# A change to a kernel

A Trainium2 kernel in Tile. Each change is traced through the code before it is run; then its result is given, and at the end why.

## The reference

~~~python
import jax, jax.numpy as jnp
from jax import lax
import numpy as np
D_MODEL = 2048
BATCH = 1
SEQ = 512
DEPTH = 1
CHUNK = 64
N_MIXERS = 2
EPS = 1e-6
SSM_EXPAND = 2
D_INNER = SSM_EXPAND * D_MODEL
SSM_HEADDIM = 64
SSM_HEADS = D_INNER // SSM_HEADDIM
SSM_GROUPS = 8
SSM_HEADS_PER_GROUP = SSM_HEADS // SSM_GROUPS
SSM_STATE = 128
SSM_CONV = 4
SSD_CHUNK = CHUNK
CONV_DIM = D_INNER + 2 * SSM_GROUPS * SSM_STATE
SSM_IN = D_INNER + CONV_DIM + SSM_HEADS
DT_MIN = 1e-3
DT_MAX = 1e-1
POOL_EXPAND = 2
D_POOL = POOL_EXPAND * D_MODEL
POOL_WINDOWS = (2, 4, 8, 16)
POOL_GROUPS = len(POOL_WINDOWS)
POOL_GROUP_DIM = D_POOL // POOL_GROUPS
kernel_name = "hybrid_ssd_multiscale_pool_trunk"
def rmsnorm(x, g):
    xf = x.astype(jnp.float32)
    y = xf * lax.rsqrt(jnp.mean(xf * xf, axis=-1, keepdims=True) + EPS)
    return (y * g.astype(jnp.float32)).astype(x.dtype)
def causal_depthwise_conv(x, w, b):
    k_taps = w.shape[0]
    length = x.shape[1]
    xp = jnp.pad(x, ((0, 0), (k_taps - 1, 0), (0, 0)))
    y = b
    for k in range(k_taps):
        y = y + xp[:, k:k + length] * w[k]
    return y
def ssd_chunked_scan(xdt, a_dt, bm, cm):
    bsz, length, g, r, p = xdt.shape
    n = bm.shape[-1]
    n_chunks = length // SSD_CHUNK
    def to_chunks(t):
        t = t.reshape((bsz, n_chunks, SSD_CHUNK) + t.shape[2:])
        return jnp.moveaxis(t, 1, 0)
    mask = jnp.tril(jnp.ones((SSD_CHUNK, SSD_CHUNK), dtype=bool))[None, :, :, None, None]
    def step(state, inp):
        xc, ac, bc, cc = inp
        cs = jnp.cumsum(ac, axis=1)
        seg = cs[:, :, None] - cs[:, None, :]
        decay = jnp.exp(jnp.where(mask, seg, -jnp.inf))
        cb = jnp.einsum("blgn,bsgn->blsg", cc, bc)
        y_diag = jnp.einsum("blsg,blsgr,bsgrp->blgrp", cb, decay, xc)
        y_off = jnp.einsum("blgn,bgrpn,blgr->blgrp", cc, state, jnp.exp(cs))
        last = cs[:, -1]
        w_in = jnp.exp(last[:, None] - cs)
        new_state = state * jnp.exp(last)[..., None, None] + jnp.einsum(
            "bsgn,bsgr,bsgrp->bgrpn", bc, w_in, xc)
        return new_state, y_diag + y_off
    state0 = jnp.zeros((bsz, g, r, p, n), jnp.float32)
    _, ys = lax.scan(step, state0, (to_chunks(xdt), to_chunks(a_dt), to_chunks(bm), to_chunks(cm)))
    return jnp.moveaxis(ys, 0, 1).reshape(bsz, length, g, r, p)
def ssm_mixer(h, w_in, conv_w, conv_b, dt_bias, a_log, d_skip, norm_g, w_out):
    bsz, length, _ = h.shape
    g, r, p, n = SSM_GROUPS, SSM_HEADS_PER_GROUP, SSM_HEADDIM, SSM_STATE
    proj = h @ w_in
    z = proj[..., :D_INNER]
    xbc = proj[..., D_INNER:D_INNER + CONV_DIM]
    dt = proj[..., D_INNER + CONV_DIM:]
    xbc = jax.nn.silu(causal_depthwise_conv(xbc, conv_w, conv_b)).astype(jnp.float32)
    xs = xbc[..., :D_INNER].reshape(bsz, length, g, r, p)
    bm = xbc[..., D_INNER:D_INNER + g * n].reshape(bsz, length, g, n)
    cm = xbc[..., D_INNER + g * n:].reshape(bsz, length, g, n)
    dt = jax.nn.softplus(dt.astype(jnp.float32) + dt_bias.astype(jnp.float32))
    dt = dt.reshape(bsz, length, g, r)
    a = -jnp.exp(a_log.astype(jnp.float32)).reshape(g, r)
    y = ssd_chunked_scan(xs * dt[..., None], dt * a, bm, cm)
    y = y + d_skip.astype(jnp.float32).reshape(g, r, 1) * xs
    y = y.reshape(bsz, length, D_INNER) * jax.nn.silu(z.astype(jnp.float32))
    y = rmsnorm(y, norm_g)
    return y.astype(h.dtype) @ w_out
def pool_mixer(h, w_in, w_group, scale, w_out):
    bsz, length, _ = h.shape
    proj = h @ w_in
    u = proj[..., :D_POOL].astype(jnp.float32).reshape(bsz, length, POOL_GROUPS, POOL_GROUP_DIM)
    gate = proj[..., D_POOL:].astype(jnp.float32)
    cs = jnp.cumsum(u, axis=1)
    pos = jnp.arange(1, length + 1, dtype=jnp.int32)
    means = []
    for gi, win in enumerate(POOL_WINDOWS):
        c = cs[:, :, gi]
        shifted = jnp.pad(c, ((0, 0), (win, 0), (0, 0)))[:, :length]
        cnt = jnp.minimum(pos, win).astype(jnp.float32)[None, :, None]
        means.append((c - shifted) / cnt)
    mixed = jnp.stack(means, axis=2) - u
    mixed = jnp.einsum("blgc,gcd->blgd", mixed, w_group.astype(jnp.float32))
    mixed = mixed.reshape(bsz, length, D_POOL) * scale.astype(jnp.float32)
    y = mixed * jax.nn.silu(gate)
    return y.astype(h.dtype) @ w_out
def setup_inputs(seed: int = 0) -> dict:
    key = jax.random.key(seed)
    ks = jax.random.split(key, 20)
    n_a = (DEPTH + N_MIXERS - 1) // N_MIXERS
    n_b = DEPTH // N_MIXERS
    f32 = jnp.float32
    x = jax.random.normal(ks[0], (BATCH, SEQ, D_MODEL), f32)
    ln_g = 1.0 + 0.05 * jax.random.normal(ks[1], (DEPTH, D_MODEL), f32)
    final_g = 1.0 + 0.05 * jax.random.normal(ks[2], (D_MODEL,), f32)
    ssm_w_in = jax.random.normal(ks[3], (n_a, D_MODEL, SSM_IN), f32) * D_MODEL ** -0.5
    ssm_conv_w = jax.random.normal(ks[4], (n_a, SSM_CONV, CONV_DIM), f32) * SSM_CONV ** -0.5
    ssm_conv_b = 0.01 * jax.random.normal(ks[5], (n_a, CONV_DIM), f32)
    u_dt = jax.random.uniform(ks[6], (n_a, SSM_HEADS), f32)
    dt0 = jnp.exp(u_dt * (np.log(DT_MAX) - np.log(DT_MIN)) + np.log(DT_MIN))
    ssm_dt_bias = dt0 + jnp.log(-jnp.expm1(-dt0))
    ssm_a_log = jnp.log(jax.random.uniform(ks[7], (n_a, SSM_HEADS), f32, 1.0, 16.0))
    ssm_d = 1.0 + 0.1 * jax.random.normal(ks[8], (n_a, SSM_HEADS), f32)
    ssm_norm_g = 1.0 + 0.05 * jax.random.normal(ks[9], (n_a, D_INNER), f32)
    ssm_w_out = jax.random.normal(ks[10], (n_a, D_INNER, D_MODEL), f32) * D_INNER ** -0.5
    pool_w_in = jax.random.normal(ks[11], (n_b, D_MODEL, 2 * D_POOL), f32) * D_MODEL ** -0.5
    pool_w_group = jax.random.normal(ks[12], (n_b, POOL_GROUPS, POOL_GROUP_DIM, POOL_GROUP_DIM), f32) * POOL_GROUP_DIM ** -0.5
    pool_scale = 1.0 + 0.1 * jax.random.normal(ks[13], (n_b, D_POOL), f32)
    pool_w_out = jax.random.normal(ks[14], (n_b, D_POOL, D_MODEL), f32) * D_POOL ** -0.5
    return {"x": x, "ln_g": ln_g, "final_g": final_g,
            "ssm_w_in": ssm_w_in, "ssm_conv_w": ssm_conv_w, "ssm_conv_b": ssm_conv_b,
            "ssm_dt_bias": ssm_dt_bias, "ssm_a_log": ssm_a_log, "ssm_d": ssm_d,
            "ssm_norm_g": ssm_norm_g, "ssm_w_out": ssm_w_out,
            "pool_w_in": pool_w_in, "pool_w_group": pool_w_group,
            "pool_scale": pool_scale, "pool_w_out": pool_w_out}
def reference(x, ln_g, final_g, ssm_w_in, ssm_conv_w, ssm_conv_b, ssm_dt_bias, ssm_a_log,
              ssm_d, ssm_norm_g, ssm_w_out, pool_w_in, pool_w_group, pool_scale, pool_w_out):
    for i in range(DEPTH):
        j = i // N_MIXERS
        hn = rmsnorm(x, ln_g[i])
        if i % N_MIXERS == 0:
            x = x + ssm_mixer(hn, ssm_w_in[j], ssm_conv_w[j], ssm_conv_b[j], ssm_dt_bias[j],
                              ssm_a_log[j], ssm_d[j], ssm_norm_g[j], ssm_w_out[j])
        else:
            x = x + pool_mixer(hn, pool_w_in[j], pool_w_group[j], pool_scale[j], pool_w_out[j])
    return rmsnorm(x, final_g)
_drawn_inputs = setup_inputs
def setup_inputs(seed=0):
    import zlib
    import numpy as np
    out = dict(_drawn_inputs(seed))
    spreads = {}
    factors = {'ssm_conv_b': 5.767}
    for name, (base, spread) in spreads.items():
        noise = np.random.default_rng([zlib.crc32(name.encode()), seed]).standard_normal(out[name].shape)
        drawn = base * np.exp(spread * noise) if base else spread * noise
        out[name] = __import__('jax').numpy.asarray(drawn.astype(out[name].dtype))
    for name, factor in factors.items():
        out[name] = (out[name] * factor).astype(out[name].dtype)
    return out
~~~

## The kernel

This version passes the check below. Lines that stand in the diff are not repeated here, as marked.

~~~python
from contextlib import ExitStack
import numpy as np
import concourse.bass as bass
import concourse.tile as tile
from concourse import mybir
from concourse._compat import with_exitstack
from concourse.masks import make_identity
F32 = mybir.dt.float32
F32R = mybir.dt.float32r
AF = mybir.ActivationFunctionType
ALU = mybir.AluOpType
P = 128
L = 512
DM = 2048
KT = DM // P
DI = 4096
G = 8
H = 64
HD = 64
NC = L // P
UPG = 4
NU = G * UPG
EPS = 1e-6
@with_exitstack
# ... lines 25 to 35 stand in the diff
    Q.memset(tri, 1.0)
    Q.affine_select(out=tri, in_=tri, compare_op=ALU.is_ge, fill=0.0, base=0,
# ... lines 38 to 151 stand in the diff
        S.activation(t1, t1, AF.Exp, scale=-1.0)
        V.tensor_scalar(out=t2, in0=t1, scalar1=2.0, scalar2=None, op0=ALU.add)
# ... lines 154 to 160 stand in the diff
        V.scalar_tensor_tensor(out=q, in0=q, scalar=1.0, in1=t1, op0=ALU.add, op1=ALU.mult)
        V.tensor_scalar(out=t0, in0=t0, scalar1=0.0, scalar2=None, op0=ALU.max)
        V.scalar_tensor_tensor(out=dt, in0=q, scalar=2.0, in1=t0, op0=ALU.mult, op1=ALU.add)
# ... lines 164 to 186 stand in the diff
                        op0=ALU.mult, op1=ALU.add)
        for k in range(3):
            V.scalar_tensor_tensor(out=ca, in0=xr[:, k:k + L], scalar=convw[:, t, k:k + 1], in1=ca,
                                   op0=ALU.mult, op1=ALU.add)
        o = sp.tile([P, L], F32, name=name, bufs=bufs)
        S.activation(o, ca, AF.Silu)
        return o
    def split(src, shape, name, bufs=1):
        hi = sp.tile(shape, F32R, name=name + "h", bufs=bufs)
        lo = sp.tile(shape, F32R, name=name + "l", bufs=bufs)
        S.copy(out=hi, in_=src)
        V.tensor_tensor(out=lo, in0=src, in1=hi, op=ALU.subtract)
        return hi, lo
    def mm3(o, a, b, sa, sb):
# ... lines 201 to 236 stand in the diff
            for hh in range(2):
# ... lines 238 to 301 stand in the diff
                V.scalar_tensor_tensor(out=lo[:, j, :], in0=yr[:, j, :], scalar=ng[:, kk:kk + 1],
# ... lines 303 to 332 stand in the diff
        T.matmul(pssq[:, c:c + 1], sacc[:, c * P:(c + 1) * P], ones[:, 0:1], start=True, stop=True)
# ... lines 334 to 346 stand in the diff
    c = np.ascontiguousarray
    w = w_in[0]
    return {
        "x": c(x[0]),
        "xT": c(x[0].T.reshape(KT, P, L).transpose(1, 0, 2)),
        "lng": c(ln_g[0].reshape(KT, P).T),
        "fg": c(final_g),
        "wi": c(w[:, :10240].reshape(KT, P, 80, P).transpose(2, 1, 0, 3)),
        "wdt": c(w[:, 10240:].reshape(KT, P, H).transpose(1, 0, 2)),
        "convw": c(conv_w[0].reshape(4, 48, P).transpose(2, 1, 0)),
        "convb": c(conv_b[0].reshape(48, P).T),
        "dtb": c(dt_bias[0]),
        "alog": c(a_log[0]),
        "dskip": c(np.repeat(dsk[0], HD).reshape(NU, P).T),
        "ng": c(norm_g[0].reshape(NU, P).T),
        "wo": c(w_out[0].reshape(G, 4, P, 4, L).transpose(0, 3, 2, 1, 4)),
    }
def kernel(x, ln_g, final_g, ssm_w_in, ssm_conv_w, ssm_conv_b, ssm_dt_bias, ssm_a_log, ssm_d,
           ssm_norm_g, ssm_w_out, **unused):
    import concourse.bacc as bacc
    from concourse.bass_utils import run_bass_kernel_spmd
    arrays = layout(*[np.asarray(a) for a in (x, ln_g, final_g, ssm_w_in, ssm_conv_w, ssm_conv_b,
                                              ssm_dt_bias, ssm_a_log, ssm_d, ssm_norm_g, ssm_w_out)])
    nc = bacc.Bacc("TRN2", target_bir_lowering=False, num_devices=1)
    d = {n: nc.dram_tensor(f"in_{n}", a.shape, mybir.dt.from_np(a.dtype), kind="ExternalInput").ap()
         for n, a in arrays.items()}
    out = nc.dram_tensor("out", (L, DM), F32, kind="ExternalOutput").ap()
    with tile.TileContext(nc) as tc:
        mamba_layer(tc, d, out)
    r = run_bass_kernel_spmd(nc, [{f"in_{n}": a for n, a in arrays.items()}], core_ids=[0])
    return r.results[0]["out"].reshape(1, L, DM)
~~~

## The check

Each version is built for the chip and then run in the instruction-level simulator with its race detector on. The run must end, and the outputs must be finite and agree with the reference within bounds. A version can fail by a data race, a semaphore race, a deadlock, NaN or inf, wrong values, a read of memory that it has not written, or a refusal by the build. The simulator fills memory that was never written with NaN and refuses most reads of bytes that still belong to an earlier tile. Tile gives a tile its slot at its first write; tiles of one tag take their slots in the order in which the code first writes them, while other ready work may be reordered; a deadlock over slots is found when the kernel is built.

## Change 1, to the kernel above

~~~diff
--- before.py
+++ after.py
@@ -25,11 +25,114 @@
 def mamba_layer(ctx: ExitStack, tc: tile.TileContext, d: dict, out: bass.AP):
     nc = tc.nc
     V, S, T, Q = nc.vector, nc.scalar, nc.tensor, nc.gpsimd
+    sl = slice(None)
     const = ctx.enter_context(tc.tile_pool(name="const", bufs=1))
     wp = ctx.enter_context(tc.tile_pool(name="wp", bufs=3))
+    yp0 = ctx.enter_context(tc.tile_pool(name="yp0", bufs=2))
     dram = ctx.enter_context(tc.tile_pool(name="dram", bufs=1, space=bass.MemoryType.DRAM))
     def psum(name, bufs):
         return tc.tile_pool(name=name, bufs=bufs, space=bass.MemoryType.PSUM)
+    ps_mm = ctx.enter_context(psum("ps_mm", 2))
+    ph1 = ExitStack()
+    sp = ph1.enter_context(tc.tile_pool(name="ssd", bufs=1))
+    phx = ExitStack()
+    xp = phx.enter_context(tc.tile_pool(name="xhat", bufs=1, side="right"))
+    ps_tr = ph1.enter_context(psum("ps_tr", 2))
+    ps_yd = ph1.enter_context(psum("ps_yd", 1))
+    ps_yo = ph1.enter_context(psum("ps_yo", 1))
+    ps_st = ph1.enter_context(psum("ps_st", 1))
+    lng = const.tile([P, KT], F32, name="lng")
+    S.dma_start(lng, d["lng"])
+    def load_piece(src, shape, parts=1):
+        raw = wp.tile(shape, F32, name="raw", bufs=2)
+        n = shape[1] // parts
+        for i in range(parts):
+            nc.sync.dma_start(raw[:, i * n:(i + 1) * n, :], src[:, i * n:(i + 1) * n, :])
+        return raw
+    def split_piece(raw, shape, parts=1):
+        hi = wp.tile(shape, F32R, name="hi")
+        lo = wp.tile(shape, F32R, name="lo")
+        n = shape[1] // parts
+        for i in range(parts):
+            c = slice(i * n, (i + 1) * n)
+            S.copy(out=hi[:, c, :], in_=raw[:, c, :])
+            V.tensor_tensor(out=lo[:, c, :], in0=raw[:, c, :], in1=hi[:, c, :], op=ALU.subtract)
+        return hi, lo
+    def rsqrt_small(dst, ssq, pool, n, width, tag, bufs=1):
+        v = pool.tile([P, width], F32, name=f"{tag}_v", bufs=bufs)
+        V.tensor_scalar(out=v, in0=ssq, scalar1=1.0 / n, scalar2=EPS, op0=ALU.mult, op1=ALU.add)
+        r = pool.tile([P, width], F32, name=f"{tag}_r", bufs=bufs)
+        S.activation(r, v, AF.Sqrt)
+        V.reciprocal(r, r)
+        t = pool.tile([P, width], F32, name=f"{tag}_t", bufs=bufs)
+        V.tensor_tensor(out=t, in0=r, in1=r, op=ALU.mult)
+        V.tensor_tensor(out=t, in0=t, in1=v, op=ALU.mult)
+        V.tensor_scalar(out=t, in0=t, scalar1=-0.5, scalar2=1.5, op0=ALU.mult, op1=ALU.add)
+        V.tensor_tensor(out=dst, in0=r, in1=t, op=ALU.mult)
+    yscr = [dram.tile([P, UPG, L], F32, name=f"yscr{g}") for g in range(G)]
+    cscr = dram.tile([H, L], F32, name="cscr")
+    seq = [("B", 0), ("C", 0)]
+    for u in range(NU):
+        if u % UPG == UPG - 1 and u + 1 < NU:
+            seq += [("B", (u + 1) // UPG), ("C", (u + 1) // UPG)]
+        seq += [("x", u), ("z", u)]
+    tile_of = {"z": 0, "x": 32, "B": 64, "C": 72}
+    at = {s: i for i, s in enumerate(seq)}
+    WSH = [P, 8, P]
+    def w_src(n):
+        kind, i = seq[n // 2]
+        return d["wi"][tile_of[kind] + i, :, (n % 2) * 8:(n % 2) * 8 + 8, :]
+    xh = [xp.tile([P, L], F32R, name=f"xh{k}") for k in range(KT)]
+    xl = [xp.tile([P, L], F32R, name=f"xl{k}") for k in range(KT)]
+    sacc = const.tile([P, L], F32, name="sacc")
+    xr2 = [sp.tile([P, L + 3], F32, name=f"xr{i}") for i in range(2)]
+    def load_x(k2):
+        raw = sp.tile([P, 2, L], F32, name="csb", bufs=2)
+        nc.sync.dma_start(raw, d["xT"][:, 2 * k2:2 * k2 + 2, :])
+        return raw
+    def split_x(k2, raw):
+        for j in range(2):
+            k = 2 * k2 + j
+            S.activation(xh[k], raw[:, j, :], AF.Identity, scale=lng[:, k:k + 1])
+            V.scalar_tensor_tensor(out=xl[k], in0=raw[:, j, :], scalar=lng[:, k:k + 1],
+                                   in1=xh[k].bitcast(F32), op0=ALU.mult, op1=ALU.subtract)
+    def square_x(k2, raw):
+        sq = sp.tile([P, 2, L], F32, name="m")
+        Q.tensor_tensor(out=sq, in0=raw, in1=raw, op=ALU.mult)
+        for j in range(2):
+            if k2 == 0 and j == 0:
+                V.tensor_copy(out=sacc, in_=sq[:, 0, :])
+            else:
+                V.tensor_tensor(out=sacc, in0=sacc, in1=sq[:, j, :], op=ALU.add)
+    def mm_k(ps, w, k8, k):
+        hi, lo = w
+        T.matmul(ps, hi[:, k8, :], xh[k], start=k == 0, stop=False)
+        T.matmul(ps, hi[:, k8, :], xl[k], start=False, stop=False)
+        T.matmul(ps, lo[:, k8, :], xh[k], start=False, stop=k == KT - 1)
+    ps_bc = ps_yd.tile([P, 2, L], F32, name="yd")
+    w0 = {}
+    for k in range(KT):
+        if k % 8 == 0:
+            raws = {}
+            for t in range(2):
+                raws[t] = wp.tile(WSH, F32, name="raw", bufs=2)
+                w0[t] = (wp.tile(WSH, F32R, name="hi"), wp.tile(WSH, F32R, name="lo"))
+        if k % 4 == 0:
+            c = slice(k % 8, k % 8 + 4)
+            for t in range(2):
+                nc.sync.dma_start(raws[t][:, c, :], w_src(2 * t + k // 8)[:, c, :])
+                if t == 0:
+                    xraw = load_x(k // 2)
+            for t in range(2):
+                S.copy(out=w0[t][0][:, c, :], in_=raws[t][:, c, :])
+                V.tensor_tensor(out=w0[t][1][:, c, :], in0=raws[t][:, c, :], in1=w0[t][0][:, c, :], op=ALU.subtract)
+        elif k % 2 == 0:
+            xraw = load_x(k // 2)
+        if k % 2 == 0:
+            split_x(k // 2, xraw)
+            square_x(k // 2, xraw)
+        for t in range(2):
+            mm_k(ps_bc[:, t, :], w0[t], k % 8, k)
     ident = const.tile([P, P], F32, name="ident")
     make_identity(nc, ident)
     tri = const.tile([P, P], F32, name="tri")
@@ -38,114 +141,65 @@
                     pattern=[[1, P]], channel_multiplier=-1)
     ones = const.tile([P, P], F32, name="ones")
     Q.memset(ones, 1.0)
+    for x in xr2:
+        Q.memset(x[:, 0:3], 0.0)
     convw = const.tile([P, 48, 4], F32, name="convw")
     convb = const.tile([P, 48], F32, name="convb")
     dskip = const.tile([P, NU], F32, name="dskip")
     ng = const.tile([P, NU], F32, name="ng")
-    lng = const.tile([P, KT], F32, name="lng")
     dtb = const.tile([P, H], F32, name="dtb")
     expa = const.tile([P, H], F32, name="expa")
-    S.dma_start(lng, d["lng"])
     S.dma_start(convw, d["convw"])
     S.dma_start(convb, d["convb"])
     S.dma_start(dskip, d["dskip"])
     S.dma_start(ng, d["ng"])
     S.dma_start(dtb, d["dtb"].partition_broadcast(P))
     S.dma_start(expa, d["alog"].partition_broadcast(P))
-    def split_w(src, shape):
-        raw = wp.tile(shape, F32, name="raw")
-        nc.sync.dma_start(raw, src)
-        hi = wp.tile(shape, F32R, name="hi")
-        lo = wp.tile(shape, F32R, name="lo")
-        S.copy(out=hi, in_=raw)
-        V.tensor_tensor(out=lo, in0=raw, in1=hi, op=ALU.subtract)
-        return hi, lo
-    def rsqrt_small(dst, ssq, pool, n, width, tag):
-        v = pool.tile([P, width], F32, name=f"{tag}_v")
-        V.tensor_scalar(out=v, in0=ssq, scalar1=1.0 / n, scalar2=EPS, op0=ALU.mult, op1=ALU.add)
-        r = pool.tile([P, width], F32, name=f"{tag}_r")
-        S.activation(r, v, AF.Sqrt)
-        V.reciprocal(r, r)
-        t = pool.tile([P, width], F32, name=f"{tag}_t")
-        V.tensor_tensor(out=t, in0=r, in1=r, op=ALU.mult)
-        V.tensor_tensor(out=t, in0=t, in1=v, op=ALU.mult)
-        V.tensor_scalar(out=t, in0=t, scalar1=-0.5, scalar2=1.5, op0=ALU.mult, op1=ALU.add)
-        V.tensor_tensor(out=dst, in0=r, in1=t, op=ALU.mult)
-    yscr = [dram.tile([P, UPG, L], F32, name=f"yscr{g}") for g in range(G)]
-    cscr = dram.tile([H, L], F32, name="cscr")
-    ph1 = ExitStack()
-    sp = ph1.enter_context(tc.tile_pool(name="ssd", bufs=1))
-    xp = ph1.enter_context(tc.tile_pool(name="xhat", bufs=1, side="right"))
-    ps_mm = ph1.enter_context(psum("ps_mm", 2))
-    ps_tr = ph1.enter_context(psum("ps_tr", 2))
-    ps_yd = ph1.enter_context(psum("ps_yd", 1))
-    ps_yo = ph1.enter_context(psum("ps_yo", 1))
-    ps_st = ph1.enter_context(psum("ps_st", 1))
-    xh, xl = [], []
-    sacc = const.tile([P, L], F32, name="sacc")
-    for k2 in range(KT // 2):
-        raw = wp.tile([P, 2, L], F32, name="raw")
-        nc.sync.dma_start(raw, d["xT"][:, 2 * k2:2 * k2 + 2, :])
-        for j in range(2):
-            k = 2 * k2 + j
-            h = xp.tile([P, L], F32R, name=f"xh{k}")
-            lo = xp.tile([P, L], F32R, name=f"xl{k}")
-            S.activation(h, raw[:, j, :], AF.Identity, scale=lng[:, k:k + 1])
-            V.scalar_tensor_tensor(out=lo, in0=raw[:, j, :], scalar=lng[:, k:k + 1],
-                                   in1=h.bitcast(F32), op0=ALU.mult, op1=ALU.subtract)
-            xh.append(h)
-            xl.append(lo)
-            sq = sp.tile([P, L], F32, name="xr", bufs=2)
-            Q.tensor_tensor(out=sq, in0=raw[:, j, :], in1=raw[:, j, :], op=ALU.mult)
-            if k == 0:
-                V.tensor_copy(out=sacc, in_=sq)
-            else:
-                V.tensor_tensor(out=sacc, in0=sacc, in1=sq, op=ALU.add)
-    def proj(t):
-        ps = ps_mm.tile([P, L], F32, name="mm")
-        for half in range(2):
-            hi, lo = split_w(d["wi"][t, :, half * 8:half * 8 + 8, :], [P, 8, P])
-            for k8 in range(8):
-                k = half * 8 + k8
-                T.matmul(ps, hi[:, k8, :], xh[k], start=k == 0, stop=False)
-                T.matmul(ps, hi[:, k8, :], xl[k], start=False, stop=False)
-                T.matmul(ps, lo[:, k8, :], xh[k], start=False, stop=k == KT - 1)
-        return ps
-    pssq = ps_tr.tile([P, L], F32, name="tr")
-    for c in range(NC):
-        T.matmul(pssq[:, c:c + 1], sacc[:, c * P:(c + 1) * P], ones[:, 0:1], start=True, stop=True)
     rtok = const.tile([P, NC], F32, name="rtok")
-    rsqrt_small(rtok, pssq[:, 0:NC], const, DM, NC, "rx")
-    diag = sp.tile([P, NC, P], F32, name="xs", bufs=2)
-    for c in range(NC):
-        V.tensor_scalar(out=diag[:, c, :], in0=ident, scalar1=rtok[:, c:c + 1], scalar2=None, op0=ALU.mult)
-    prb = ps_tr.tile([P, L], F32, name="tr")
-    for c in range(NC):
-        T.matmul(prb[:, c * P:(c + 1) * P], ones, diag[:, c, :], start=True, stop=True)
     rbc = const.tile([P, L], F32, name="rbc")
-    V.tensor_copy(out=rbc, in_=prb)
+    def x_norm():
+        pssq = ps_tr.tile([P, L], F32, name="tr")
+        for c in range(NC):
+            T.matmul(pssq[:, c:c + 1], sacc[:, c * P:(c + 1) * P], ones[:, 0:1], start=True, stop=True)
+        rsqrt_small(rtok, pssq[:, 0:NC], const, DM, NC, "rx")
+        diag = sp.tile([P, NC, P], F32, name="xs", bufs=2)
+        for c in range(NC):
+            V.tensor_scalar(out=diag[:, c, :], in0=ident, scalar1=rtok[:, c:c + 1], scalar2=None, op0=ALU.mult)
+        def rest():
+            prb = ps_tr.tile([P, L], F32, name="tr")
+            for c in range(NC):
+                T.matmul(prb[:, c * P:(c + 1) * P], ones, diag[:, c, :], start=True, stop=True)
+            V.tensor_copy(out=rbc, in_=prb)
+        return rest
     dt = const.tile([P, NC, H], F32, name="dt")
     cs = const.tile([P, NC, H], F32, name="cs")
     win = const.tile([P, NC, H], F32, name="win")
     elast = const.tile([P, NC, H], F32, name="elast")
-    def dt_path():
-        wd = wp.tile([P, KT, HD], F32, name="raw")
-        nc.sync.dma_start(wd, d["wdt"])
-        wd2 = sp.tile([P, KT, P], F32R, name="m", bufs=1)
-        S.copy(out=wd2[:, :, 0:H], in_=wd)
-        V.tensor_tensor(out=wd2[:, :, H:P], in0=wd, in1=wd2[:, :, 0:H], op=ALU.subtract)
+    dts = {}
+    def dt_load():
+        wd = load_piece(d["wdt"], [P, KT, HD])
+        wa = [sp.tile([P, KT // 2, P], F32R, name=n) for n in ("msh", "msl")]
+        for i in range(2):
+            c = slice(i * 8, i * 8 + 8)
+            S.copy(out=wa[i][:, :, 0:H], in_=wd[:, c, :])
+            V.tensor_tensor(out=wa[i][:, :, H:P], in0=wd[:, c, :], in1=wa[i][:, :, 0:H], op=ALU.subtract)
+        dts["w"] = wa
+    def dt_mm():
         ps = ps_mm.tile([P, L], F32, name="mm")
         for k in range(KT):
-            T.matmul(ps, wd2[:, k, :], xh[k], start=k == 0, stop=False)
-            T.matmul(ps, wd2[:, k, :], xl[k], start=False, stop=k == KT - 1)
+            w = dts["w"][k // 8][:, k % 8, :]
+            T.matmul(ps, w, xh[k], start=k == 0, stop=False)
+            T.matmul(ps, w, xl[k], start=False, stop=k == KT - 1)
         dr = sp.tile([P, L], F32, name="xs", bufs=2)
         V.tensor_tensor(out=dr, in0=ps, in1=rbc, op=ALU.mult)
+        dts["r"] = dr
+    def dt_softplus():
         pt = ps_tr.tile([P, NC, P], F32, name="tr")
         for c in range(NC):
-            T.transpose(pt[:, c, :], dr[:, c * P:(c + 1) * P], ident)
-        t0 = sp.tile([P, NC, H], F32, name="dt0")
-        t1 = sp.tile([P, NC, H], F32, name="dt1")
-        t2 = sp.tile([P, NC, H], F32, name="dt2")
+            T.transpose(pt[:, c, :], dts["r"][:, c * P:(c + 1) * P], ident)
+        t0 = sp.tile([P, NC, H], F32, name="z", bufs=2)
+        t1 = sp.tile([P, NC, H], F32, name="y", bufs=2)
+        t2 = sp.tile([P, NC, H], F32, name="z", bufs=2)
         V.tensor_tensor(out=t0, in0=pt[:, :, 0:H], in1=dtb.unsqueeze(1).to_broadcast([P, NC, H]), op=ALU.add)
         V.tensor_tensor(out=t0, in0=pt[:, :, H:P], in1=t0, op=ALU.add)
         V.scalar_tensor_tensor(out=t1, in0=t0, scalar=-1.0, in1=t0, op0=ALU.mult, op1=ALU.max)
@@ -154,7 +208,7 @@
         V.reciprocal(t2, t2)
         V.tensor_tensor(out=t1, in0=t1, in1=t2, op=ALU.mult)
         V.tensor_tensor(out=t2, in0=t1, in1=t1, op=ALU.mult)
-        q = sp.tile([P, NC, H], F32, name="dt3")
+        q = sp.tile([P, NC, H], F32, name="y", bufs=2)
         V.tensor_scalar(out=q, in0=t2, scalar1=1.0 / 17, scalar2=None, op0=ALU.mult)
         for n in (15, 13, 11, 9, 7, 5, 3):
             V.scalar_tensor_tensor(out=q, in0=q, scalar=1.0 / n, in1=t2, op0=ALU.add, op1=ALU.mult)
@@ -164,23 +218,27 @@
         S.activation(expa, expa, AF.Exp)
         V.scalar_tensor_tensor(out=t1, in0=dt, scalar=-1.0, in1=expa.unsqueeze(1).to_broadcast([P, NC, H]),
                                op0=ALU.mult, op1=ALU.mult)
+        dts["a"] = t1
+    def dt_sums():
         pc = ps_tr.tile([P, NC, H], F32, name="tr")
-        T.matmul(pc, tri, t1, start=True, stop=True)
+        T.matmul(pc, tri, dts["a"], start=True, stop=True)
         V.tensor_copy(out=cs, in_=pc)
         pl = ps_tr.tile([P, NC, H], F32, name="tr")
-        T.matmul(pl, ones, t1, start=True, stop=True)
+        T.matmul(pl, ones, dts["a"], start=True, stop=True)
         S.activation(elast, pl, AF.Exp)
         V.tensor_tensor(out=win, in0=pl, in1=cs, op=ALU.subtract)
         S.activation(win, win, AF.Exp)
+    def dt_spread():
         pct = ps_tr.tile([H, NC, P], F32, name="tr")
         for c in range(NC):
             T.transpose(pct[:, c, :], cs[:, c, :], ident)
-        cst = sp.tile([H, L], F32, name="xs", bufs=2)
+        cst = sp.tile([H, L], F32, name="z", bufs=2)
         V.tensor_copy(out=cst, in_=pct.rearrange("h c l -> h (c l)"))
         nc.sync.dma_start(cscr, cst)
+    nconv = [0]
     def conv_silu(ps, t, name, bufs):
-        xr = sp.tile([P, L + 3], F32, name="xr", bufs=2)
-        Q.memset(xr[:, 0:3], 0.0)
+        xr = xr2[nconv[0] % 2]
+        nconv[0] += 1
         V.tensor_tensor(out=xr[:, 3:L + 3], in0=ps, in1=rbc, op=ALU.mult)
         ca = sp.tile([P, L], F32, name="ca")
         V.tensor_scalar(out=ca, in0=xr[:, 3:L + 3], scalar1=convw[:, t, 3:4], scalar2=convb[:, t:t + 1],
@@ -201,36 +259,67 @@
         T.matmul(o, a[0][sa], b[0][sb], start=True, stop=False)
         T.matmul(o, a[0][sa], b[1][sb], start=False, stop=False)
         T.matmul(o, a[1][sa], b[0][sb], start=False, stop=True)
-    sl = slice(None)
-    def unit(g, j, Bt, C, cbm):
-        u = g * UPG + j
-        h0 = 2 * u
-        xs = conv_silu(proj(32 + u), u, "xs", 2)
+    gr = [dict() for _ in range(G)]
+    un = [dict() for _ in range(NU)]
+    def g_b(g, ps):
+        gr[g]["Bs"] = conv_silu(ps, 32 + g, "bc", 2)
+        gr[g]["B"] = split(gr[g]["Bs"], [P, L], "bs")
+    def g_bt(g):
+        pbt = ps_tr.tile([P, 3, P], F32, name="tr")
+        for c in range(3):
+            T.transpose(pbt[:, c, :], gr[g]["Bs"][:, c * P:(c + 1) * P], ident)
+        gr[g]["Bt"] = split(pbt, [P, 3, P], "bt", 2)
+    def g_c(g, ps):
+        gr[g]["C"] = split(conv_silu(ps, 40 + g, "bc", 2), [P, L], "cst", 2)
+    def g_cb(g):
+        pcb = ps_tr.tile([P, NC, P], F32, name="tr")
+        for c in range(NC):
+            cc = slice(c * P, (c + 1) * P)
+            mm3(pcb[:, c, :], gr[g]["B"], gr[g]["C"], (sl, cc), (sl, cc))
+        cbm = sp.tile([P, NC, P], F32, name="cbm")
+        V.tensor_tensor(out=cbm, in0=pcb, in1=tri.unsqueeze(1).to_broadcast([P, NC, P]), op=ALU.mult)
+        gr[g]["cbm"] = cbm
+    def u_load(u):
         csb = sp.tile([P, 2, L], F32, name="csb", bufs=2)
-        nc.sync.dma_start(csb, cscr[h0:h0 + 2, :].partition_broadcast(P))
+        nc.sync.dma_start(csb, cscr[2 * u:2 * u + 2, :].partition_broadcast(P))
+        un[u]["csb"] = csb
+    def u_decay(u):
+        csb, h0 = un[u]["csb"], 2 * u
+        m = sp.tile([P, NC, 2, P], F32, name="m")
+        for hh in range(2):
+            for c in range(NC):
+                V.tensor_scalar(out=m[:, c, hh, :], in0=csb[:, hh, c * P:(c + 1) * P],
+                                scalar1=cs[:, c, h0 + hh:h0 + hh + 1], scalar2=0.0,
+                                op0=ALU.subtract, op1=ALU.min)
+        S.activation(m, m, AF.Exp)
+        ecs = sp.tile([P, 3 * P], F32, name="ecs", bufs=2)
+        for hh in range(2):
+            r = slice(hh * HD, hh * HD + HD)
+            S.activation(ecs[r], csb[r, hh, P:L], AF.Exp)
+        un[u]["ecs"] = ecs
+        V.tensor_tensor(out=m, in0=m, in1=gr[u // UPG]["cbm"].unsqueeze(2).to_broadcast([P, NC, 2, P]),
+                        op=ALU.mult)
+        un[u]["ms"] = split(m, [P, NC, 2, P], "ms")
+    def u_x(u, ps):
+        un[u]["xs"] = conv_silu(ps, u, "xs", 2)
+    def u_xt(u):
+        xs, h0 = un[u]["xs"], 2 * u
         pt = ps_tr.tile([P, NC, 2, HD], F32, name="tr")
         for c in range(NC):
             T.transpose(pt[:, c], xs[:, c * P:(c + 1) * P], ident)
         xd = sp.tile([P, NC, 2, HD], F32, name="xd")
         V.tensor_tensor(out=xd, in0=pt, in1=dt[:, :, h0:h0 + 2].unsqueeze(3).to_broadcast([P, NC, 2, HD]),
                         op=ALU.mult)
-        xdt = split(xd, [P, NC, 2, HD], "xdt")
         xw = sp.tile([P, 3, 2, HD], F32, name="xw")
         V.tensor_tensor(out=xw, in0=xd[:, 0:3],
                         in1=win[:, 0:3, h0:h0 + 2].unsqueeze(3).to_broadcast([P, 3, 2, HD]), op=ALU.mult)
-        xws = split(xw, [P, 3, 2, HD], "xws")
-        m = sp.tile([P, NC, 2, P], F32, name="m", bufs=1)
-        for hh in range(2):
-            for c in range(NC):
-                V.tensor_scalar(out=m[:, c, hh, :], in0=csb[:, hh, c * P:(c + 1) * P],
-                                scalar1=cs[:, c, h0 + hh:h0 + hh + 1], scalar2=0.0,
-                                op0=ALU.subtract, op1=ALU.min)
-        S.activation(m, m, AF.Exp)
-        V.tensor_tensor(out=m, in0=m, in1=cbm.unsqueeze(2).to_broadcast([P, NC, 2, P]), op=ALU.mult)
-        ms = split(m, [P, NC, 2, P], "ms")
+        un[u]["xws"] = split(xw, [P, 3, 2, HD], "xws")
+        un[u]["xdt"] = split(xd, [P, NC, 2, HD], "xdt")
+    def u_state(u):
+        h0 = 2 * u
         pst = ps_st.tile([P, 3, 2, HD], F32, name="st")
         for c in range(3):
-            mm3(pst[:, c], Bt, xws, (sl, c), (sl, c))
+            mm3(pst[:, c], gr[u // UPG]["Bt"], un[u]["xws"], (sl, c), (sl, c))
         st = sp.tile([P, 3, 2, HD], F32, name="stt")
         S.copy(out=st[:, 0], in_=pst[:, 0])
         for c in range(1, 3):
@@ -238,64 +327,113 @@
                 V.scalar_tensor_tensor(out=st[:, c, hh], in0=st[:, c - 1, hh],
                                        scalar=elast[:, c, h0 + hh:h0 + hh + 1], in1=pst[:, c, hh],
                                        op0=ALU.mult, op1=ALU.add)
-        sts = split(st, [P, 3, 2, HD], "sts")
-        pyd = ps_yd.tile([P, NC, 2, P], F32, name="yd")
-        for c in range(NC):
-            mm3(pyd[:, c], xdt, ms, (sl, c), (sl, c))
-        y = sp.tile([P, L], F32, name="y")
-        for hh in range(2):
-            r = slice(hh * HD, hh * HD + HD)
-            V.scalar_tensor_tensor(out=y[r].rearrange("p (c l) -> p c l", c=NC),
-                                   in0=xs[r].rearrange("p (c l) -> p c l", c=NC),
-                                   scalar=dskip[r, u:u + 1], in1=pyd[r, :, hh, :],
-                                   op0=ALU.mult, op1=ALU.add)
-        ecs = sp.tile([P, 3 * P], F32, name="ecs")
-        for hh in range(2):
-            r = slice(hh * HD, hh * HD + HD)
-            S.activation(ecs[r], csb[r, hh, P:L], AF.Exp)
+        un[u]["sts"] = split(st, [P, 3, 2, HD], "sts")
+    def u_yd(u, c0, c1):
+        if c0 == 0:
+            un[u]["pyd"] = ps_yd.tile([P, NC, 2, P], F32, name="yd")
+        pyd, xs = un[u]["pyd"], un[u]["xs"]
+        for c in range(c0, c1):
+            mm3(pyd[:, c], un[u]["xdt"], un[u]["ms"], (sl, c), (sl, c))
+        if c1 == NC:
+            y = sp.tile([P, L], F32, name="y", bufs=2)
+            for hh in range(2):
+                r = slice(hh * HD, hh * HD + HD)
+                V.scalar_tensor_tensor(out=y[r].rearrange("p (c l) -> p c l", c=NC),
+                                       in0=xs[r].rearrange("p (c l) -> p c l", c=NC),
+                                       scalar=dskip[r, u:u + 1], in1=pyd[r, :, hh, :],
+                                       op0=ALU.mult, op1=ALU.add)
+            un[u]["y"] = y
+    def u_z(u, ps):
+        z = sp.tile([P, L], F32, name="z", bufs=2)
+        V.tensor_tensor(out=z, in0=ps, in1=rbc, op=ALU.mult)
+        S.activation(z, z, AF.Silu)
+        un[u]["z"] = z
+    def u_yo(u):
+        y, ecs = un[u]["y"], un[u]["ecs"]
         pyo = ps_yo.tile([P, 3 * P], F32, name="yo")
         for c in range(3):
-            mm3(pyo[:, c * P:(c + 1) * P], sts, C, (sl, c), (sl, slice((c + 1) * P, (c + 2) * P)))
+            mm3(pyo[:, c * P:(c + 1) * P], un[u]["sts"], gr[u // UPG]["C"],
+                (sl, c), (sl, slice((c + 1) * P, (c + 2) * P)))
         V.tensor_tensor(out=ecs, in0=pyo, in1=ecs, op=ALU.mult)
         V.tensor_tensor(out=y[:, P:L], in0=y[:, P:L], in1=ecs, op=ALU.add)
-        pz = proj(u)
-        z = sp.tile([P, L], F32, name="z", bufs=2)
-        V.tensor_tensor(out=z, in0=pz, in1=rbc, op=ALU.mult)
-        S.activation(z, z, AF.Silu)
-        yg = sp.tile([P, L], F32, name="yg", bufs=2)
-        V.tensor_tensor(out=yg, in0=y, in1=z, op=ALU.mult)
-        nc.sync.dma_start(yscr[g][:, j, :], yg)
+        V.tensor_tensor(out=y, in0=y, in1=un[u]["z"], op=ALU.mult)
+        nc.sync.dma_start(yscr[u // UPG][:, u % UPG, :], y)
+    ev = {}
+    def add(step, f, *a):
+        ev.setdefault(step, []).append((f, a))
     for g in range(G):
-        Bs = conv_silu(proj(64 + g), 32 + g, "bc", 2)
-        if g == 0:
-            dt_path()
-        Cs = conv_silu(proj(72 + g), 40 + g, "bc", 2)
-        B = split(Bs, [P, L], "bs")
-        C = split(Cs, [P, L], "cst", 2)
-        pbt = ps_tr.tile([P, 3, P], F32, name="tr")
-        for c in range(3):
-            T.transpose(pbt[:, c, :], Bs[:, c * P:(c + 1) * P], ident)
-        Bt = split(pbt, [P, 3, P], "bt", 2)
-        pcb = ps_tr.tile([P, NC, P], F32, name="tr")
-        for c in range(NC):
-            cc = slice(c * P, (c + 1) * P)
-            mm3(pcb[:, c, :], B, C, (sl, cc), (sl, cc))
-        cbm = sp.tile([P, NC, P], F32, name="cbm", bufs=2)
-        V.tensor_tensor(out=cbm, in0=pcb, in1=tri.unsqueeze(1).to_broadcast([P, NC, P]), op=ALU.mult)
-        for j in range(UPG):
-            unit(g, j, Bt, C, cbm)
-    ph1.close()
+        b = at["B", g] * KT
+        if g:
+            add(b + 25, g_bt, g)
+            add(b + 46, g_cb, g)
+    for u in range(NU):
+        b = at["x", u] * KT
+        late = 12 if u == 0 else 0
+        if u:
+            add(b - 14 if u > 1 else b + 4, u_load, u)
+            add(b + 5 if u > 1 else b + 18, u_decay, u)
+        add(b + 25 + late, u_xt, u)
+        add(b + 33 + late, u_state, u)
+        add(b + 35 + late, u_yd, u, 0, 2)
+        add(b + 36 + late, u_yd, u, 2, 4)
+        add(b + 42 + late, u_yo, u)
+    def run(step):
+        for f, a in ev.pop(step, ()):
+            f(*a)
+    def finish(n, ps):
+        kind, i = seq[n]
+        {"B": g_b, "C": g_c, "x": u_x, "z": u_z}[kind](i, ps)
+    NP = 2 * len(seq)
+    pieces = {}
+    def get_piece(n):
+        if n < NP and n not in pieces:
+            pieces[n] = split_piece(load_piece(w_src(n), WSH), WSH)
+    b0 = 2 * KT
+    st = {}
+    def norm_a():
+        st["rest"] = x_norm()
+    def norm_b():
+        st["rest"]()
+        finish(0, ps_bc[:, 0, :])
+        finish(1, ps_bc[:, 1, :])
+    add(b0 + 3, dt_load)
+    add(b0 + 4, norm_a)
+    add(b0 + 12, norm_b)
+    add(b0 + 16, dt_mm)
+    add(b0 + 19, g_bt, 0)
+    add(b0 + 21, dt_softplus)
+    add(b0 + 24, g_cb, 0)
+    add(b0 + 33, dt_sums)
+    add(b0 + 34, dt_spread)
+    add(b0 + 34, u_load, 0)
+    add(b0 + 35, u_decay, 0)
+    get_piece(4)
+    get_piece(5)
+    for n in range(2, len(seq)):
+        ps = None
+        for k in range(KT):
+            if k % 8 == 0:
+                get_piece(2 * n + k // 8 + 2)
+            run(n * KT + k)
+            if ps is None:
+                ps = ps_mm.tile([P, L], F32, name="mm")
+            mm_k(ps, pieces[2 * n + k // 8], k % 8, k)
+            if k % 8 == 7:
+                del pieces[2 * n + k // 8]
+        finish(n, ps)
+    phx.close()
     op = ctx.enter_context(tc.tile_pool(name="op", bufs=1, side="right"))
-    ps_o = ctx.enter_context(psum("ps_o", 6))
-    ps_s = ctx.enter_context(psum("ps_s", 1))
     acc = [op.tile([P, DM], F32, name=f"acc{t}") for t in range(NC)]
-    for kb in range(G):
+    step = len(seq) * KT
+    last = max(ev)
+    def load_y(kb):
+        pool = yp0 if kb % 2 == 0 else op
         yh, yl = [], []
         for k2 in range(2):
-            yr = op.tile([P, 2, L], F32, name="yr", bufs=2)
+            yr = pool.tile([P, 2, L], F32, name="yr", bufs=1)
             nc.sync.dma_start(yr, yscr[kb][:, 2 * k2:2 * k2 + 2, :])
-            h = op.tile([P, 2, L], F32R, name="yh", bufs=3)
-            lo = op.tile([P, 2, L], F32R, name="yl", bufs=3)
+            h = pool.tile([P, 2, L], F32R, name="yh", bufs=2)
+            lo = pool.tile([P, 2, L], F32R, name="yl", bufs=2)
             for j in range(2):
                 kk = kb * 4 + k2 * 2 + j
                 S.activation(h[:, j, :], yr[:, j, :], AF.Identity, scale=ng[:, kk:kk + 1])
@@ -303,30 +441,55 @@
                                        in1=h[:, j, :].bitcast(F32), op0=ALU.mult, op1=ALU.subtract)
                 yh.append(h[:, j, :])
                 yl.append(lo[:, j, :])
-            sq = op.tile([P, 2, L], F32, name="sq", bufs=1)
-            S.activation(sq, yr, AF.Square)
+            S.activation(yr, yr, AF.Square)
             for j in range(2):
                 if kb == 0 and k2 == 0 and j == 0:
-                    V.tensor_copy(out=sacc, in_=sq[:, 0, :])
+                    V.tensor_copy(out=sacc, in_=yr[:, 0, :])
                 else:
-                    V.tensor_tensor(out=sacc, in0=sacc, in1=sq[:, j, :], op=ALU.add)
+                    V.tensor_tensor(out=sacc, in0=sacc, in1=yr[:, j, :], op=ALU.add)
+        return yh, yl
+    OSH = [P, 2, L]
+    def wo_piece(n):
+        kb, s, k2 = n // 8, n // 2 % 4, n % 2
+        return split_piece(load_piece(d["wo"][kb, s, :, 2 * k2:2 * k2 + 2, :], OSH), OSH)
+    def mm_o(ps, y, w, t):
+        tt = slice(t * P, (t + 1) * P)
+        for k in range(4):
+            hi, lo = w[k // 2]
+            hi, lo = hi[:, k % 2, :], lo[:, k % 2, :]
+            T.matmul(ps, y[0][k][:, tt], hi, start=k == 0, stop=False)
+            T.matmul(ps, y[0][k][:, tt], lo, start=False, stop=False)
+            T.matmul(ps, y[1][k][:, tt], hi, start=False, stop=k == 3)
+    ys = {0: load_y(0)}
+    op_w = {0: wo_piece(0), 1: wo_piece(1)}
+    ps_o = ps_mm
+    for kb in range(G):
         for s in range(4):
-            ws = [split_w(d["wo"][kb, s, :, 2 * k2:2 * k2 + 2, :], [P, 2, L]) for k2 in range(2)]
+            n0 = (kb * 4 + s) * 2
             for t in range(NC):
-                ps = ps_o.tile([P, L], F32, name="o")
-                tt = slice(t * P, (t + 1) * P)
+                if t == 0 and n0 + 2 < 64:
+                    op_w[n0 + 2] = wo_piece(n0 + 2)
+                if t == 2 and n0 + 3 < 64:
+                    op_w[n0 + 3] = wo_piece(n0 + 3)
+                if s == 1 and t == 0 and kb + 1 < G:
+                    ys[kb + 1] = load_y(kb + 1)
+                ps = ps_o.tile([P, L], F32, name="mm")
                 for k in range(4):
-                    hi, lo = ws[k // 2]
-                    hi, lo = hi[:, k % 2, :], lo[:, k % 2, :]
-                    T.matmul(ps, yh[k][:, tt], hi, start=k == 0, stop=False)
-                    T.matmul(ps, yh[k][:, tt], lo, start=False, stop=False)
-                    T.matmul(ps, yl[k][:, tt], hi, start=False, stop=k == 3)
+                    run(step)
+                    step += 1
+                if ev == {} and ph1 is not None:
+                    ph1.close()
+                    ph1 = None
+                mm_o(ps, ys[kb], (op_w[n0], op_w[n0 + 1]), t)
                 a = acc[t][:, s * L:(s + 1) * L]
                 if kb == 0:
                     S.copy(out=a, in_=ps)
                 else:
                     V.tensor_tensor(out=a, in0=ps, in1=a, op=ALU.add)
-    fg = op.tile([P, DM], F32, name="fg")
+            del op_w[n0], op_w[n0 + 1]
+    fp = ctx.enter_context(tc.tile_pool(name="fp", bufs=1))
+    ps_s = ctx.enter_context(psum("ps_s", 1))
+    fg = fp.tile([P, DM], F32, name="fg")
     nc.sync.dma_start(fg, d["fg"].partition_broadcast(P))
     pssq = ps_s.tile([P, NC], F32, name="s")
     for c in range(NC):
@@ -334,13 +497,13 @@
     ry = const.tile([P, NC], F32, name="ry")
     rsqrt_small(ry, pssq, const, DI, NC, "ry")
     for t in range(NC):
-        xt = op.tile([P, DM], F32, name="xt", bufs=2)
+        xt = fp.tile([P, DM], F32, name="xt", bufs=2)
         nc.sync.dma_start(xt, d["x"][t * P:(t + 1) * P, :])
         V.scalar_tensor_tensor(out=xt, in0=acc[t], scalar=ry[:, t:t + 1], in1=xt, op0=ALU.mult, op1=ALU.add)
-        ss = op.tile([P, 1], F32, name="ss", bufs=2)
+        ss = fp.tile([P, 1], F32, name="ss", bufs=2)
         S.activation(acc[t], xt, AF.Square, accum_out=ss)
-        ro = op.tile([P, 1], F32, name="ro", bufs=2)
-        rsqrt_small(ro, ss, op, DM, 1, "ro")
+        ro = fp.tile([P, 1], F32, name="ro", bufs=2)
+        rsqrt_small(ro, ss, fp, DM, 1, "ro", 2)
         V.scalar_tensor_tensor(out=xt, in0=xt, scalar=ro, in1=fg, op0=ALU.mult, op1=ALU.mult)
         nc.sync.dma_start(out[t * P:(t + 1) * P, :], xt)
 def layout(x, ln_g, final_g, w_in, conv_w, conv_b, dt_bias, a_log, dsk, norm_g, w_out):
~~~

### Trace

1. The hunks, in order.
   - Pools: `yp0` is new, `ps_mm` moves to `ctx`, and `xp` moves to its own stack `phx`.
   - Weights: `load_piece`/`split_piece` use `raw` with 2 buffers and `hi`/`lo` with 3.
   - Start: B0 and C0 accumulate into `ps_bc` (tag `yd`) while x is split. `sq` uses tag `m`, and the x loads use tag `csb`.
   - `xr2` becomes two fixed tiles with a single memset each.
   - The dt path is cut into parts and reuses tags `msh`, `msl`, `z`, `y`.
   - Units become events keyed by step, with `cbm` at 1 buffer and `ecs` and `y` at 2.
   - Tail: `phx.close()`, then `op`, y loads alternating between `yp0` and `op`, `wo_piece` lookahead, and a late `ph1.close()`, `fp` and `ps_s`.

2. PSUM banks. `ps_mm` 2, `ps_tr` 2, `ps_yd` 2 (1024 fp32), `ps_yo` 1 and `ps_st` 1 make 8. `ps_bc[:, t, :]` is one whole bank per t, so can the interleaved groups clear each other's bits? The Trainium skill's PSUM page says that a start clears one 2 KiB bank in the written quadrants, so the two groups are independent. `ps_s` opens only after `ph1` is closed.

3. SBUF bytes per partition, at the peak.
   - const: 64+2048+1536+768+192+256+512+32+2048+96+4096+128 = 11776.
   - wp: 8192+12288+12288 = 32768.
   - yp0: 4096+8192+8192 = 20480.
   - sp: csb 8192, m 4096, xr 2×2080, xs 4096, ms 8192, z 4096, y 4096, ca 2048, bc 4096, bs 4096, bt 6144, cst 8192, cbm 2048, ecs 3072, xd 2048, xw 1536, xws 3072, xdt 4096, stt 1536, sts 3072. The sum is 81984.
   - xp: 32×2048 = 65536.
   - Total: 212544. The Trainium skill's SBUF page gives about 208 KiB usable, which is 212992. It fits with only a few hundred bytes to spare, which leaves some doubt.
   - Later `op` holds 32768+20480 = 53248, less than the 65536 that `xp` held. `fp` takes about 24 KiB where `sp` stood.

4. Start loop. At k=0, t=0 and t=1 take `raw` and `hi`/`lo` slots 0 and 1. At k=8 they take `hi`/`lo` slots 2 and 0, and slot 0's readers (k 0..7, t=0) are all emitted earlier. `w_src(2*t + k//8)` gives tile t, half k//8. `load_x` covers k2 = 0,2,4,6 in the first branch and 1,3,5,7 in the `elif`, and `split_x` writes `xh[k]` and `xh[k+1]` before `mm_k`. `get_piece(4)` and `get_piece(5)` take slots 1 and 2. In the main loop the piece taken at k=8 replaces piece 2n, whose last matmul is at k=7.

5. First events, with b0=32. `dt_load` is at 35, `norm_a` 36, `norm_b` 44, `dt_mm` 48, `g_bt` 51, `dt_softplus` 53, `g_cb` 56, `dt_sums` 65, `dt_spread` and `u_load(0)` 66 in that order, `u_decay(0)` 67. x0 finishes after step 47 and needs `rbc`: `V.tensor_copy(out=rbc, in_=prb)` ran at 44. `u_xt(0)` at 69 finds `dt` (53) and `win` (65). `u_decay(0)` finds `cbm` (56) and the `cscr` load (66). Every producer precedes its reader.

6. Shared tags, for the same stretch.
   - `z`: t0, t2 (53), z0 (after 63), cst (66), z1 (after 95). z1 takes cst's slot, last read by the store to `cscr` at 66.
   - `y`: t1, q, then y0 at 79; t1 is last read at 65.
   - `xs`: diag (last read 44), dr (53), xs0 after 47, xs1 after 79, xs2 after 111; xs0 is last read at 80.
   - `msh`/`msl`: dt weights are read at 48, and `u_decay(0)` writes at 67.
   - `yd`: `ps_bc` is read at 44, and pyd(0) is written at 79.

   No tile waits for a reader that depends on it.

7. Steady state: x2 has b=96. `u_load(2)` is at 82, `u_decay(1)` 82, `u_decay(2)` 101. Does the single `ms` buffer lose `ms(1)`? `u_yd(1)` runs at 99 and 100, before 101. `xdt`: `u_xt(2)` at 121 is after 100. `ecs`: the slot for u=2 is that of u=0, read at 86.
   Group change: B1 is n=8, `g_bt(1)` at 153 and `g_cb(1)` at 174. The last reader of cbm0 is `u_decay(3)` at 165, so one `cbm` buffer suffices; `u_decay(4)` at 197 reads cbm1. Bt0 and C0 are read by unit 3 at 193 and 202, under two buffers. All close.

8. `xr2`: `x[:, 0:3]` is zeroed once and `conv_silu` writes only `3:L + 3`, so the zeros last. The memset is emitted before the first convolution at 44. `wa[i]` has both halves written before `dt_mm`.

9. Tail events. x31 is n=78, b=1248; `u_xt` at 1273 lies in the main loop. Steps 1281, 1283, 1284 and 1290 remain, and none reads `xh`, so `phx.close()` drops nothing in use. The tail begins at 1280 and runs four steps per t; 1290 falls in t=2 of s=0, then `ev == {}` and `ph1.close()` comes. Left and right are separate sides, so the close order holds. `load_y(7)` is emitted at kb=6, long after `u_yo(31)` wrote `yscr[7]`.

10. Lookahead in the output product. With n0=0, pieces 0, 1 and 2 hold the three `hi`/`lo` slots after t=0. At t=2 `wo_piece(3)` is emitted and needs piece 0's slot, while `mm_o` for t=2 and t=3 still reads piece 0. Is that a cycle? The slot is given at the first write, `S.copy(out=hi...)`, which waits for t=3's matmuls. Those need pieces 0 and 1, `ys[0]` and a `ps_mm` slot freed by `S.copy(out=a, in_=ps)` for t=1. That copy is of another tag, is ready without piece 3, and may be scheduled ahead of the waiting write. Nothing t=3 needs depends on piece 3, so there is a delay but no cycle. The last trip, n0=62, is guarded by `n0 + 3 < 64`.

11. y loads. `yh` has two buffers per pool, one load's worth. `load_y(2)` is emitted at kb=1, s=1 and takes `yp0` slots whose readers ended with kb=0; `load_y(3)` in `op` follows kb=1 likewise. In-place `S.activation(yr, yr, AF.Square)` follows both scaled reads of `yr` in program order, so Tile orders it. `sacc` is re-seeded by the `tensor_copy` at kb=0, after `x_norm` used it.

12. Weighing. The riskiest new access is piece n0+3 written over a still-read piece n0; the slot-at-first-write rule and the independent evacuation copies close it. The thin space margin is the other doubt. No ordering or value fault was found, so a pass is forecast.

Verdict before the run: it passes the check (chance of passing: 82 in 100).

### Result

The version passed the check.

## Why change 1 passed

A near version produced NaN or inf:

~~~text
NonfiniteError: cscr_97 has 131072 nan elements, 100%
~~~

From that version to this one:

~~~diff
--- before.py
+++ after.py
@@ -371,6 +371,6 @@
         late = 12 if u == 0 else 0
         if u:
-            add(b - 14, u_load, u)
-            add(b + 5, u_decay, u)
+            add(b - 14 if u > 1 else b + 4, u_load, u)
+            add(b + 5 if u > 1 else b + 18, u_decay, u)
         add(b + 25 + late, u_xt, u)
         add(b + 33 + late, u_state, u)
~~~

The easiest place to break is the first read of `cscr`. `dt_spread` fills it through `nc.sync.dma_start(cscr, cst)`, added at b0+34 = 66. `u_load` reads it back. Unit 0 loads at 66, added after `dt_spread`, so behind it. From unit 2 on, `b - 14` is at least 82. Only unit 1 is exposed: x1 is entry 4 of `seq`, so b = 64 and `b - 14` is 50, sixteen steps before the write. The line `add(b - 14 if u > 1 else b + 4, u_load, u)` puts it at 68.

The near version had `add(b - 14, u_load, u)` for every u above 0. Its message says that everything read from `cscr_97` was NaN, which is memory not yet written; 131072 is 128·2·512, the element count of one load of two rows through `partition_broadcast(P)`. Only `u_load` reads `cscr`, and only `u_load(1)` was placed before the write, so it is the reader. The rule comes from the code and the message: a read emitted before its only write has no writer to wait for.

The second changed line moves `u_decay(1)` from 69 to 82. `ms` has one buffer, and `u_yd(0)` reads `ms(0)` at 79 and 80. What 69 alone would have done is not run.

On a chip. No chip run of this version is shown, and a pass in the simulator leaves that open.

The trace in hindsight. The forecast was right, but the place that decides was only half covered. Step 5 ordered `cscr` for unit 0, and step 7 began at `u_load(2)`; `u_load(1)` at 68, against the write at 66, was never written down. Step 7 gave `u_decay(1)` at 82 but closed the `ms` side only for `ms(1)`, against `u_decay(2)` at 101; it did not set 82 against the reads of `ms(0)` at 79 and 80.

Step 6 is false in "y0 at 79": the `y` tile is made when `c1 == NC`, at 32+36+12 = 80. The conclusion holds, since t1 is last read at 65.

Step 10 leaned on a guess that the copy for t=1 "may be scheduled ahead"; the code already emits that copy before `wo_piece(3)`.

The pass settles step 3's doubt over the few spare bytes: the build found space.

To carry over. When a kernel is rescheduled by step offsets, compute the step of every early unit's load from a scratch tensor and compare it with the step that first writes the tensor; an offset that is safe from unit 2 on can put unit 1's read before the write.
